# A change to a kernel

A Trainium2 kernel in Tile for eight cores. Each change is traced through the code before it is run; then its result is given, and at the end why.

## The inputs

From the reference program:

~~~python
D_MODEL = 1024
BATCH = 1
SEQ = 2048
DEPTH = 1
D_MIX = D_MODEL
A_WIDTH = D_MIX // 2
A_GROUPS = 4
A_CH = A_WIDTH // A_GROUPS
CHUNK = 128
SB_WIDTH = D_MIX - A_WIDTH
SB_HEADS = 8
SB_HEAD_DIM = SB_WIDTH // SB_HEADS
QBLK = 128
IN_WIDTH = 2 * A_WIDTH + 3 * SB_WIDTH
MEM_LEN = 256
X_HEADS = 4
X_HEAD_DIM = D_MODEL // X_HEADS
N_GROUPS = 4
EXPERTS_PER_GROUP = 8
N_EXPERTS = N_GROUPS * EXPERTS_PER_GROUP
TOP_K = 2
D_EXPERT = D_MODEL // 2
MOE_BLOCK = 128
EPS = 1e-6
kernel_name = "hybrid_gmlp_stickbreak_hiermoe_trunk"
_drawn_inputs = setup_float32
def setup_float32(seed: int = 0) -> dict:
    key = jax.random.key(0)
    ks = jax.random.split(key, 32)
    f32 = jnp.float32
    n = lambda k, shape, s: jax.random.normal(k, shape, f32) * s
    gain = lambda k, shape: 1.0 + 0.05 * jax.random.normal(k, shape, f32)
    L, D = DEPTH, D_MODEL
    return {
        "x": jax.random.normal(ks[0], (BATCH, SEQ, D), f32),
        "mem": jax.random.normal(ks[1], (BATCH, MEM_LEN, D), f32),
        "norm_mix": gain(ks[2], (L, D)),
        "w_in": n(ks[3], (L, D, IN_WIDTH), D ** -0.5),
        "v_norm": gain(ks[4], (L, A_GROUPS, A_CH)),
        "w_spatial": n(ks[5], (L, A_GROUPS, CHUNK, CHUNK), CHUNK ** -0.5),
        "b_spatial": gain(ks[6], (L, A_GROUPS, CHUNK)),
        "out_norm_a": gain(ks[7], (L, A_WIDTH)),
        "out_norm_b": gain(ks[8], (L, SB_WIDTH)),
        "w_out": n(ks[9], (L, D_MIX, D), D_MIX ** -0.5),
        "norm_cross": gain(ks[10], (L, D)),
        "norm_mem": gain(ks[11], (L, D)),
        "w_xq": n(ks[12], (L, D, D), D ** -0.5),
        "w_xk": n(ks[13], (L, D, D), D ** -0.5),
        "w_xv": n(ks[14], (L, D, D), D ** -0.5),
        "w_xo": n(ks[15], (L, D, D), D ** -0.5),
        "norm_moe": gain(ks[16], (L, D)),
        "w_group": n(ks[17], (L, D, N_GROUPS), D ** -0.5),
        "b_group": n(ks[18], (L, N_GROUPS), 0.01),
        "w_router": n(ks[19], (L, D, N_EXPERTS), D ** -0.5),
        "b_router": n(ks[20], (L, N_EXPERTS), 0.01),
        "w1": n(ks[21], (L, N_EXPERTS, D, D_EXPERT), D ** -0.5),
        "w3": n(ks[22], (L, N_EXPERTS, D, D_EXPERT), D ** -0.5),
        "w2": n(ks[23], (L, N_EXPERTS, D_EXPERT, D), D_EXPERT ** -0.5),
        "norm_final": gain(ks[24], (D,)),
    }
def setup_float32(seed=0):
    import zlib
    import numpy as np
    out = dict(_drawn_inputs(seed))
    spreads = {}
    factors = {'norm_cross': 5.245,
     'norm_mem': 4.79,
     'b_group': 33.108,
     'b_router': 33.081,
     'norm_moe': 5.006}
    for name, (base, spread) in spreads.items():
        noise = np.random.default_rng([zlib.crc32(name.encode()), seed]).standard_normal(out[name].shape)
        drawn = base * np.exp(spread * noise) if base else spread * noise
        out[name] = __import__('jax').numpy.asarray(drawn.astype(out[name].dtype))
    for name, factor in factors.items():
        out[name] = (out[name] * factor).astype(out[name].dtype)
    return out
def setup_inputs():
    return {k: jnp.asarray(v).astype(jnp.bfloat16) for k, v in setup_float32(0).items()}
~~~

## The kernel

This version passes the check below. Parts that the changes do not touch are left out, as marked.

~~~python
import numpy as np
from contextlib import ExitStack
import ml_dtypes
# ... lines 4 to 9 stand in the diff
    tile_mesh_einops_device,
)
BF = mybir.dt.bfloat16
F32 = mybir.dt.float32
F16 = mybir.dt.float16
U32 = mybir.dt.uint32
AF = mybir.ActivationFunctionType
OP = mybir.AluOpType
AX = mybir.AxisListType
G8 = [list(range(8))]
EPS = 1e-6
# ... lines 21 to 26 stand in the diff
def _consts():
    i = np.arange(128)
    eye = np.eye(128, dtype=np.float32)
    maskneg = np.where(i[None, :] >= i[:, None], -1.0e6, 0.0).astype(np.float32)
    ustrict = (i[:, None] < i[None, :]).astype(np.float32)
    ones = np.ones((128, 128), np.float32)
    dshift = (i[:, None] == i[None, :] - 1).astype(np.float32) - eye
    ecarry = np.zeros((128, 128), np.float32)
    ecarry[127, 0] = 1.0
# ... lines 36 to 42 stand in the diff
    nc = tc.nc
    pid = nc.partition_id()
    out = outs[0]
    mm = nc.tensor.matmul
    vec, act, pool = nc.vector, nc.scalar, nc.gpsimd
    es = ExitStack()
    const = es.enter_context(tc.sbuf_pool(name="const", bufs=1))
    psum = es.enter_context(tc.psum_pool(name="psum", bufs=2))
    small = es.enter_context(tc.sbuf_pool(name="small", bufs=2))
    midb = es.enter_context(tc.sbuf_pool(name="midb", bufs=1))
    slots = es.enter_context(tc.sbuf_pool(name="slots", bufs=1, reuse_waits="tile"))
    def ps_z(dt=F32, n=1024):
        return psum.tile([128, n], dt, name="z", tag="z")
    def ps_tp(dt=F32):
        return psum.tile([128, 512 if dt == F32 else 1024], dt, name="tp", tag="tp")
    def ps_acc():
        return psum.tile([128, 512], F32, name="acc", tag="acc")
    def slot(name, tag, pl=None):
        return (pl or slots).tile([128, 8, D], BF, name=name, tag=tag)
    def brow(pl, name, src, n):
        t = pl.tile([128, n], BF, name=name)
        nc.sync.dma_start(t[:], src.to_broadcast([128, n]))
        return t
    attn = ExitStack()
    at = attn.enter_context(tc.sbuf_pool(name="attn", bufs=1))
    gm = ExitStack()
    gp = gm.enter_context(tc.sbuf_pool(name="gmlp", bufs=1))
    early = ExitStack()
    ep = early.enter_context(tc.sbuf_pool(name="early", bufs=1))
    xo = midb.tile([128, 2, D], BF, name="xo")
    memt = gp.tile([128, 2, D], BF, name="memt")
    wqkv = ep.tile([128, 8, 192], BF, name="wqkv")
# ... lines 75 to 81 stand in the diff
    for j in range(3):
        nc.sync.dma_start(
            wqkv[:, :, 64 * j : 64 * j + 64],
            ins["w_in"][0, :, bass.ds(pid * 64 + (1024 + 512 * j), 64)].rearrange("(k p) c -> p k c", p=128),
        )
    grow = ep.tile([16, 128], BF, name="grow")
    nc.sync.dma_start(grow[0:8, :], ins["norm_mix"][0, :].rearrange("(a b) -> a b", a=8))
# ... lines 89 to 95 stand in the diff
    idh = const.tile([128, 128], F16, name="idh")
# ... lines 97 to 103 stand in the diff
        t = small.tile([128, 16], F32, name="rstd_t")
        vec.tensor_scalar(t[:, 0:width], ss_ap, 1.0 / n, EPS, op0=OP.mult, op1=OP.add)
        pool.tensor_tensor(out_ap, t[:, 0:width], mhalf[:, 0:width], op=OP.pow)
    xT = [gp.tile([128, 8, 128], BF, name=f"xT{t}") for t in range(2)]
    junk = gp.tile([128, D], BF, name="junk")
    st4 = small.tile([128, 4], F32, name="st4")
    rr4 = small.tile([128, 4], F32, name="rr4")
    xg = [ep.tile([128, 8, 8, 128], BF, name=f"xg{t}") for t in range(2)]
    rs = ep.tile([128, 8, 2], F32, name="rs")
    for t in range(2):
        tp = ps_tp(BF)
        for k in range(8):
            nc.tensor.transpose(tp[:, k * 128 : k * 128 + 128], xo[:, t, k * 128 : k * 128 + 128], idb)
        vec.tensor_copy(xT[t][:].rearrange("p k n -> p (k n)"), tp[:])
    for t in range(2):
        act.activation(junk[:], xo[:, t], AF.Square, accum_out=st4[:, t : t + 1])
    for t in range(2):
        act.activation(junk[:], memt[:, t], AF.Square, accum_out=st4[:, 2 + t : 3 + t])
    rstd(rr4[:, 0:2], st4[:, 0:2], D, 2)
    rstd(rr4[:, 2:4], st4[:, 2:4], D, 2)
    AGP = "R p f -> S p R f"
    with tc.collective(replica_groups=G8, shared_outs=[xg[0][:], rs[:], xg[1][:]], sems=3) as cc:
        flat = lambda a: a[:].rearrange("p r k n -> p r (k n)")
        i0 = cc.remote_dma_broadcast_einops(
            flat(xg[0]), xT[0][:].rearrange("p k n -> p (k n)"), remote_sem=cc.sems[0], repeat=AGP
        )
        i1 = cc.remote_dma_broadcast_einops(rs[:], rr4[:, 0:2], remote_sem=cc.sems[1], repeat=AGP)
        i2 = cc.remote_dma_broadcast_einops(
            flat(xg[1]), xT[1][:].rearrange("p k n -> p (k n)"), remote_sem=cc.sems[2], repeat=AGP
        )
        cc.wait_inc(cc.sems[0], i0, acquire=[xg[0][:]])
        cc.wait_inc(cc.sems[1], i1, acquire=[rs[:]])
        cc.wait_inc(cc.sems[2], i2, acquire=[xg[1][:]])
    gtp = ps_tp(BF)
    nc.tensor.transpose(gtp[:, 0:12], grow[0:12, :], idb[0:12, 0:12])
    gT = const.tile([128, 12], F32, name="gT")
    vec.tensor_copy(gT[:], gtp[:, 0:12])
    qa = at.tile([128, S], F16, name="qa")
    ka = at.tile([128, S], F16, name="ka")
    kl = at.tile([128, S], F16, name="kl")
    v2 = at.tile([128, 16, 128], F16, name="v2")
    dv2 = at.tile([128, 16, 128], F16, name="dv2")
    yb = midb.tile([128, 16, 64], F32, name="yb")
    ybr = midb.tile([128, 8, 128], F32, name="ybr")
    yTh = midb.tile([128, 8, 256], BF, name="yTh")
    yTl = midb.tile([128, 8, 256], F16, name="yTl")
    kv = midb.tile([128, 8, 1024], F16, name="kv")
# ... lines 151 to 205 left out
    def attention(aw):
        P = []
# ... lines 208 to 214 left out
        def A(p):
# ... lines 216 to 228 left out
        def B(i):
            p = P[i]
            w = p["w"]
            tt = aw.tile([128, 1024], F32, name="tt", bufs=4)
# ... lines 233 to 238 left out
        def C(p, i):
            w = p["w"]
            nb = w // 128
# ... lines 242 to 245 left out
                nc.tensor.transpose(ph[:, j * 128 : j * 128 + 128], hv(p["tt"][:, j * 128 : j * 128 + 128]), idb)
            act.copy(th[:, 0:w], ph[:, 0:w])
            pl = ps_tp(F16)
# ... lines 249 to 293 left out
        act.activation(o, src, AF.Square, accum_out=st[:, c0 : c0 + 1])
    def row_rstd(srcs, n, junk, tag):
        st = small.tile([128, 4], F32, name="st_" + tag)
        rr = small.tile([128, 4], F32, name="rr_" + tag)
        for j, s_ in enumerate(srcs):
            sumsq(s_, st, j, junk)
        rstd(rr[:, 0 : len(srcs)], st[:, 0 : len(srcs)], n, len(srcs))
        return rr
    def split_T(src, lo, hi_dst, lo_dst, n=8, lo_eng=None, ev=(None, None)):
# ... lines 303 to 355 left out
    def gmlp(gp):
# ... lines 357 to 360 left out
        for t in range(2):
            ts_ = slice(t * 128, t * 128 + 128)
            for n in range(2):
                ns = slice(n * 512, n * 512 + 512)
# ... lines 365 to 406 left out
        for t in range(2):
            ya.append(gp.tile([128, 512], F32, name=f"ya{t}", tag=f"vl{t}x", bufs=1))
# ... lines 409 to 427 left out
        for t in range(2):
            ts_ = slice(t * 128, t * 128 + 128)
            tph, tpl = ps_tp(BF), ps_tp(F16)
            for k in range(4):
                ks = slice(k * 128, k * 128 + 128)
                nc.tensor.transpose(tph[:, ks], hv(ya[t][:, ks]), idb)
            for k in range(4):
                ks = slice(k * 128, k * 128 + 128)
                nc.tensor.transpose(tpl[:, ks], vl[t][:, ks], idh[:])
            act.copy(yTh[:, 0:4, ts_], tph[:, 0:512].rearrange("p (k m) -> p k m", k=4))
            vec.tensor_copy(yTl[:, 0:4, ts_], tpl[:, 0:512].rearrange("p (k m) -> p k m", k=4))
            yield
    def zipgen(main, other):
        alive = True
        for _ in main:
            if alive:
                alive = next(other, 0) is None
        while alive:
            alive = next(other, 0) is None
# ... lines 447 to 452 left out
    vec.tensor_tensor(w32[:], wqkv[:], gT[:, 0:8].unsqueeze(2).to_broadcast([128, 8, 192]), op=OP.mult)
    act.copy(wh[:], w32[:])
    vec.tensor_tensor(wl[:], w32[:], wh[:], op=OP.subtract)
    for _ in mk:
        pass
    for t, h in ((0, 0), (0, 1), (1, 0), (1, 1)):
        for _ in stage_a(t, h):
            pass
        if (t, h) == (0, 0):
            dep = xg[1][0:1, 0, 0, 0:1]
            act.copy(g_mix[0:1, 0:1], dep)
            nc.sync.dma_start(g_mix[:], ins["norm_mix"][0:1, :].to_broadcast([128, D]))
            load_late(wuv, ins["w_in"][0, :, 0:1024], dep)
            act.copy(wsn[0:1, 0, 0:1], dep)
            nc.sync.dma_start(wsn[:], ins["w_spatial"][0].rearrange("g t s -> t g s"))
            nc.sync.dma_start(g_vn[:], ins["v_norm"][0:1].rearrange("o g c -> o (g c)").to_broadcast([128, 512]))
            nc.sync.dma_start(g_oa[:], ins["out_norm_a"][0:1, :].to_broadcast([128, 512]))
            load_late(wo, ins["w_out"][0], dep)
    h1T()
    for c in range(4):
        delta_v(c)
    tile_mesh_allgather_device(tc, kv[:], kvs[:].rearrange("p a b -> p (a b)"), AGP, replica_groups=G8)
# ... lines 475 to 486 stand in the diff
        zipgen(attention(aw), gmlp(aw))
    if dbg:
        dbg("yb", yb[:])
    tile_mesh_alltoall_device(tc, ybr[:], yb[:].rearrange("p (s t) d -> p s (t d)", s=8), replica_groups=G8)
    awx.close()
    wxq = wxq_box[0]
    gm.close()
    attn.close()
    slots2 = es.enter_context(tc.sbuf_pool(name="slots2", bufs=1, reuse_waits="tile"))
    mid = es.enter_context(tc.sbuf_pool(name="mid", bufs=1, reuse_waits="tile"))
    cst = ExitStack()
    cp = cst.enter_context(tc.sbuf_pool(name="cp", bufs=1, reuse_waits="tile"))
    wxo = slot("wxo", "s2", slots2)
    g_ob = brow(cp, "g_ob", ins["out_norm_b"][0:1, :], 512)
    g_cr = brow(cp, "g_cr", ins["norm_cross"][0:1, :], D)
    g_moe = brow(cp, "g_moe", ins["norm_moe"][0:1, :], D)
    g_fin = brow(mid, "g_fin", ins["norm_final"][:].unsqueeze(0), D)
    wr = cp.tile([128, 8, 36], BF, name="wr")
    nc.sync.dma_start(wr[:, :, 0:4], ins["w_group"][0].rearrange("(k p) c -> p k c", p=128))
    nc.sync.dma_start(wr[:, :, 4:36], ins["w_router"][0].rearrange("(k p) c -> p k c", p=128))
    br = cp.tile([128, 36], BF, name="br")
    nc.sync.dma_start(br[:, 0:4], ins["b_group"][0:1, :].to_broadcast([128, 4]))
# ... lines 509 to 523 stand in the diff
            w2s[g + j] = t[:, j]
    T2 = range(2)
    tsl = [slice(t * 128, t * 128 + 128) for t in T2]
    lo = [cp.tile([128, D], F16, name=f"lo{t}") for t in T2]
    nat = [cp.tile([128, D], F32, name=f"nat{t}") for t in T2]
    aTh = cp.tile([128, 8, 256], BF, name="aTh")
    aTl = cp.tile([128, 8, 256], F16, name="aTl")
    x1 = cp.tile([128, 2, D], F32, name="x1")
    x2 = mid.tile([128, 2, D], F32, name="x2")
    h3b = mid.tile([128, 2, D], BF, name="h3b")
    def proj_mm(p, hi, lw, w, t, k0, k1):
        for k in range(k0, k1):
            for n in range(2):
                ns = slice(n * 512, n * 512 + 512)
                mm(p[:, ns], hi[:, k, tsl[t]], w[:, k, ns], start=(k == 0), stop=False)
                mm(p[:, ns], lw[:, k, tsl[t]], w[:, k, ns], start=False, stop=(k == 7))
    po = []
    for t in T2:
        p = ps_z()
        proj_mm(p, yTh, yTl, wo, t, 0, 4)
        po.append(p)
    for t in T2:
        src = ybr[:, :, t * 64 : t * 64 + 64]
        rr = row_rstd([src], 512, lo[t], "yb%d" % t)
        vec.scalar_tensor_tensor(
            nat[t][:, 0:512].rearrange("p (h d) -> p h d", h=8),
            src,
            rr[:, 0:1],
            g_ob[:].rearrange("p (h d) -> p h d", h=8),
            op0=OP.mult,
            op1=OP.mult,
        )
        if t == 0:
            load_late(wxo, ins["w_xo"][0], ybr[0:1, 0, 0:1])
            load_w13(0, "s3", slots2)
            load_w13(1, "s4", slots2)
            load_w13(2, "s5", slots2)
        split_T(nat[t][:, 0:512], lo[t], yTh[:, 4:8, tsl[t]], yTl[:, 4:8, tsl[t]], n=4)
    for t in T2:
        proj_mm(po[t], yTh, yTl, wo, t, 4, 8)
# ... lines 564 to 570 stand in the diff
    ql = [cp.tile([128, D], F16, name=f"ql{t}") for t in T2]
    for t in T2:
        split_T(nat[t][:], lo[t], aTh[:, :, tsl[t]], aTl[:, :, tsl[t]])
    for t in T2:
        p = ps_z()
        for j in range(8):
            js = slice(j * 128, j * 128 + 128)
            for k in range(8):
                mm(p[:, js], wxq[:, k, js], aTh[:, k, tsl[t]], start=(k == 0), stop=False)
# ... lines 580 to 586 stand in the diff
            o = sp[:, h * 256 : h * 256 + 256]
            for c in range(2):
                j = 2 * h + c
                js = slice(j * 128, j * 128 + 128)
# ... lines 591 to 593 left out
        mxs = small.tile([128, 4], F32, name="mxs")
        sm = small.tile([128, 4], F32, name="sm")
        vec.reduce_max(mxs[:], sp[:].rearrange("p (h m) -> p h m", h=4), axis=AX.X)
        vec.tensor_scalar(mxs[:], mxs[:], -0.0625, None, op0=OP.mult)
        for h in range(4):
            hs = slice(h * 256, h * 256 + 256)
            act.activation(nat[t][:, hs], sp[:, hs], AF.Exp, bias=mxs[:, h : h + 1], scale=0.0625, accum_out=sm[:, h : h + 1])
        vec.reciprocal(sm[:], sm[:])
        vec.tensor_tensor(
            nat[t][:].rearrange("p (h m) -> p h m", h=4),
            nat[t][:].rearrange("p (h m) -> p h m", h=4),
            sm[:].unsqueeze(2).to_broadcast([128, 4, 256]),
            op=OP.mult,
        )
    for t in T2:
        split_T(nat[t][:], lo[t], aTh[:, :, tsl[t]], aTl[:, :, tsl[t]])
    for t in T2:
        p = ps_z()
        for j in range(8):
            js = slice(j * 128, j * 128 + 128)
# ... lines 614 to 620 left out
        act.copy(qh[t][:], p[:])
        vec.tensor_tensor(ql[t][:], p[:], qh[t][:], op=OP.subtract)
    H = nc.dram_tensor("Hall", [8, 2, 128, D], BF)
    ria = mid.tile([128, 8, 8], F32, name="ria")
    ri = mid.tile([128, 2, 4], F32, name="ri")
    for t in T2:
        p = ps_z()
        for k in range(8):
            ks = slice(k * 128, k * 128 + 128)
            for n in range(2):
                ns = slice(n * 512, n * 512 + 512)
                mm(p[:, ns], qh[t][:, ks], wxo[:, k, ns], start=(k == 0), stop=False)
                mm(p[:, ns], ql[t][:, ks], wxo[:, k, ns], start=False, stop=(k == 7))
        vec.tensor_tensor(x2[:, t], p[:], x1[:, t], op=OP.add)
# ... lines 635 to 641 stand in the diff
    vec.memset(lg[:], -1e30)
    for t in T2:
        split_T(nat[t][:], lo[t], aTh[:, :, tsl[t]], aTl[:, :, tsl[t]])
        p = ps_acc()
        for k in range(8):
            mm(p[:, 0:36], aTh[:, k, tsl[t]], wr[:, k], start=(k == 0), stop=False)
            mm(p[:, 0:36], aTl[:, k, tsl[t]], wr[:, k], start=False, stop=(k == 7))
        vec.tensor_tensor(lg[:, t, 0:4], p[:, 0:4], br[:, 0:4], op=OP.add)
        vec.tensor_tensor(lg[:, t, 8:40], p[:, 4:36], br[:, 4:36], op=OP.add)
# ... lines 651 to 714 stand in the diff
        for t in T2:
            cc.wait_inc(cc.sems[t], incs[t], acquire=[Hp[t]])
        cc.wait_inc(cc.sems[2], inc, acquire=[ria[:]])
# ... lines 718 to 866 stand in the diff
~~~

## The check

Each version is built for the chip and then run in the instruction-level simulator with its race detector on. The run must end, and the outputs must be finite and agree with the reference within bounds. A version can fail by a data race, a semaphore race, a deadlock, NaN or inf, wrong values, a read of memory that it has not written, or a refusal by the build. The simulator fills memory that was never written with NaN and refuses most reads of bytes that still belong to an earlier tile. Tile gives a tile its slot at its first write; tiles of one tag take their slots in the order in which the code first writes them, while other ready work may be reordered; a deadlock over slots is found when the kernel is built.

## Change 1, to the kernel above

~~~diff
--- before.py
+++ after.py
@@ -4,6 +4,7 @@
 import concourse.bass as bass
 import concourse.tile as tile
 from concourse import mybir
+from concourse.libnrt import PhysicalAddress, get_dma_mask_from_physical, logical_to_physical_core_id
 from concourse.kernels.custom_comms.mesh import (
     tile_mesh_allgather_device,
     tile_mesh_alltoall_device,
@@ -21,6 +22,12 @@
 S = 2048
 D = 1024
 CAP = 256
+ARMS = 512
+def _route(arm):
+    rank = arm.logical % 8
+    phys = [logical_to_physical_core_id(arm.logical - rank + r, arm.node_id_4, trn_type="TRN2") for r in range(8)]
+    pa = [PhysicalAddress.from_phys(p) for p in phys]
+    return rank, [(a.pnc, a.rid, get_dma_mask_from_physical(p, phys[0])) for a, p in zip(pa, phys)]
 def input_shard_spec():
     ax = ("core_a", "core_b", "hbm")
     return {"w_xk": (None, None, ax), "w_xv": (None, None, ax)}
@@ -36,7 +43,7 @@
     elast = np.zeros((128, 128), np.float32)
     elast[127, :] = 1.0
     causal_ts = (i[None, :] <= i[:, None]).astype(np.float32)
-    return np.concatenate([eye, ones, maskneg, ustrict, dshift, ecarry, elast, causal_ts], 1).astype(ml_dtypes.bfloat16)
+    return np.concatenate([eye, ones, maskneg, ustrict, dshift, ecarry, elast, causal_ts, ustrict - ones], 1).astype(ml_dtypes.bfloat16)
 def hv(ap):
     return ap.bitcast(BF).rearrange("p (n two) -> p n two", two=2)[:, :, 1]
 def kernel(tc, ins, outs, dbg=None):
@@ -75,7 +82,7 @@
     wxk = gp.tile([128, 8, 128], BF, name="wxk")
     wxv = gp.tile([128, 8, 128], BF, name="wxv")
     ctab = nc.inline_tensor(_consts(), name="ctab")
-    cb = const.tile([128, 8, 128], BF, name="cb")
+    cb = const.tile([128, 9, 128], BF, name="cb")
     nc.sync.dma_start(cb[:, 0:2], ctab[:, 0:256].rearrange("p (a b) -> p a b", a=2))
     for t in range(2):
         nc.sync.dma_start(xo[:, t], ins["x"][0, bass.ds(pid * 256 + t * 128, 128), :])
@@ -89,7 +96,7 @@
     nc.sync.dma_start(grow[8:12, :], ins["b_spatial"][0])
     nc.sync.dma_start(memt[:], ins["mem"][0].rearrange("(t p) d -> p t d", p=128))
     g_mem = brow(gp, "g_mem", ins["norm_mem"][0:1, :], D)
-    nc.sync.dma_start(cb[:, 2:8], ctab[:, 256:1024].rearrange("p (a b) -> p a b", a=6))
+    nc.sync.dma_start(cb[:, 2:9], ctab[:, 256:1152].rearrange("p (a b) -> p a b", a=7))
     nc.sync.dma_start(wxk[:], ins["w_xk"][0].rearrange("(k p) c -> p k c", p=128))
     nc.sync.dma_start(wxv[:], ins["w_xv"][0].rearrange("(k p) c -> p k c", p=128))
     cf = const.tile([128, 2, 128], F32, name="cf")
@@ -97,7 +104,7 @@
     vec.tensor_copy(cf[:], cb[:, 0:2])
     vec.tensor_copy(idh[:], cb[:, 0])
     idf, onesf = cf[:, 0], cf[:, 1]
-    idb, onesb, maskneg, ustr, dsh, ecar, elast, causal_ts = [cb[:, j] for j in range(8)]
+    idb, onesb, maskneg, ustr, dsh, ecar, elast, causal_ts, umone = [cb[:, j] for j in range(9)]
     mhalf = const.tile([128, 64], F32, name="mhalf")
     vec.memset(mhalf[:], -0.5)
     def rstd(out_ap, ss_ap, n, width):
@@ -475,12 +482,12 @@
     early.close()
     awx = ExitStack()
     aw = awx.enter_context(tc.sbuf_pool(name="attw", bufs=2, reuse_waits="tile"))
-    Yd = nc.dram_tensor("Yd", [S, D], BF)
-    Yr = nc.dram_tensor("Yr", [S, D], BF)
+    Yc = nc.dram_tensor("Yc", [1024, D], BF)
+    Yr = nc.dram_tensor("Yr", [1024, D], BF)
     zt = aw.tile([128, 256], BF, name="zt", bufs=1)
     pool.memzero(zt[:])
     nc.sync.dma_start(
-        Yd[:, :].rearrange("(p a) (b d) -> p (a b) d", p=128, b=4), zt[:].unsqueeze(1).to_broadcast([128, 64, 256])
+        Yc[:, :].rearrange("(p a) (b d) -> p (a b) d", p=128, b=4), zt[:].unsqueeze(1).to_broadcast([128, 32, 256])
     )
     E = mybir.EngineType
     with tc.manual_schedule(engines={E.PE, E.Activation, E.DVE, E.Pool}):
@@ -509,15 +516,16 @@
     nc.sync.dma_start(br[:, 4:36], ins["b_router"][0:1, :].to_broadcast([128, 32]))
     w13 = {}
     w2s = {}
-    def load_w13(g, tag, pl):
+    def load_w13(g, tag, pl, dep=None):
         t = pl.tile([128, 2, 8, 512], BF, name=f"w13_{g}", tag=tag)
         e = bass.ds(pid + 8 * g, 1)
-        act.copy(t[0:1, 0, 0, 0:1], ybr[0:1, 0, 0:1])
+        act.copy(t[0:1, 0, 0, 0:1], ybr[0:1, 0, 0:1] if dep is None else dep)
         nc.sync.dma_start(t[:, 0], ins["w1"][0, e].rearrange("o (k p) f -> p (o k) f", p=128))
         nc.sync.dma_start(t[:, 1], ins["w3"][0, e].rearrange("o (k p) f -> p (o k) f", p=128))
         w13[g] = t
     def load_w2(g, tag, pl):
         t = pl.tile([128, 2, 4, D], BF, name=f"w2_{g}", tag=tag)
+        act.copy(t[0:1, 0, 0, 0:1], ybr[0:1, 0, 0:1])
         for j in range(2):
             e = bass.ds(pid + 8 * (g + j), 1)
             nc.sync.dma_start(t[:, j], ins["w2"][0, e].rearrange("o (k p) f -> p (o k) f", p=128))
@@ -564,7 +572,7 @@
         vec.tensor_tensor(x1[:, t], po[t][:], xo[:, t], op=OP.add)
         rr = row_rstd([x1[:, t]], D, lo[t], "cr%d" % t)
         vec.scalar_tensor_tensor(nat[t][:], x1[:, t], rr[:, 0:1], g_cr[:], op0=OP.mult, op1=OP.mult)
-    load_w13(3, "s1", slots)
+    load_w2(0, "s1", slots)
     if dbg:
         dbg("x1", x1[:])
     qh = [cp.tile([128, D], F16, name=f"qh{t}") for t in T2]
@@ -580,7 +588,7 @@
                 mm(p[:, js], wxq[:, k, js], aTl[:, k, tsl[t]], start=False, stop=(k == 7))
         act.copy(qh[t][:], p[:])
         vec.tensor_tensor(ql[t][:], p[:], qh[t][:], op=OP.subtract)
-    load_w2(0, "s0", slots)
+    load_w2(2, "s0", slots)
     for t in T2:
         sp = ps_z()
         for h in range(4):
@@ -635,7 +643,6 @@
         rr = row_rstd([x2[:, t]], D, lo[t], "moe%d" % t)
         vec.scalar_tensor_tensor(nat[t][:], x2[:, t], rr[:, 0:1], g_moe[:], op0=OP.mult, op1=OP.mult)
         act.copy(h3b[:, t], nat[t][:])
-    load_w2(2, "s2", slots2)
     if dbg:
         dbg("x2", x2[:])
     lg = small.tile([128, 2, 40], F32, name="lg")
@@ -651,64 +658,68 @@
     itab = nc.inline_tensor(
         np.concatenate(
             [
-                np.tile(np.arange(32, dtype=np.float32)[None, :], (128, 1)),
-                (np.arange(128)[:, None] + 128 * np.arange(16)[None, :]).astype(np.float32),
+                np.tile(np.arange(32)[None, :], (128, 1)),
+                np.arange(128)[:, None] + 128 * np.arange(16)[None, :],
+                np.tile(128 * (np.arange(16)[None, :] // 2) + 1, (128, 1)),
             ],
             1,
-        ),
+        ).astype(np.float32),
         name="itab",
     )
-    it = const.tile([128, 48], F32, name="it")
-    nc.scalar.dma_start(it[:], itab[:, :])
+    it = mid.tile([128, 64], F32, name="it")
+    nc.sync.dma_start(it[:], itab[:, :])
+    own128 = it[:, 48:64]
     ctb = nc.inline_tensor((np.arange(8)[:, None] + 8 * np.arange(4)[None, :]).astype(np.float32), name="ctb")
-    cv = const.tile([128, 4], F32, name="cv")
-    nc.scalar.dma_start(cv[:], ctb[bass.ds(pid, 1), :].to_broadcast([128, 4]))
-    gix = mid.tile([128, 2, 2], F32, name="gix")
-    for t in range(2):
+    cv = mid.tile([128, 4], F32, name="cv")
+    nc.sync.dma_start(cv[:], ctb[bass.ds(pid, 1), :].to_broadcast([128, 4]))
+    itab2 = nc.inline_tensor(
+        np.concatenate([np.tile(np.arange(128)[None, :], (128, 1)), np.tile((np.arange(64) % 16 > 0)[None, :], (128, 1))], 1).astype(
+            np.float16
+        ),
+        name="itab2",
+    )
+    i2 = mid.tile([128, 192], F16, name="i2")
+    nc.sync.dma_start(i2[:], itab2[:, :])
+    iota128, rst = i2[:, 0:128], i2[:, 128:192]
+    gsel = mid.tile([128, 2], F32, name="gsel")
+    iota32, tid = it[:, 0:32], it[:, 32:48]
+    for t in T2:
         gm8 = small.tile([128, 8], F32, name="gm8")
         gi8 = small.tile([128, 8], U32, name="gi8")
-        gif = small.tile([128, 1], F32, name="gif")
-        nc.vector.max(gm8[:], lg[:, t, 0:8])
-        nc.vector.max_index(gi8[:], gm8[:], lg[:, t, 0:8])
-        nc.vector.tensor_copy(gif[:], gi8[:, 0:1])
+        vec.max(gm8[:], lg[:, t, 0:8])
+        vec.max_index(gi8[:], gm8[:], lg[:, t, 0:8])
+        vec.tensor_copy(gsel[:, t : t + 1], gi8[:, 0:1])
         ng = small.tile([128, 1], F32, name="ng")
         ge = small.tile([128, 8], F32, name="ge")
         gg = small.tile([128, 1], F32, name="gg")
-        nc.vector.tensor_scalar(ng[:], gm8[:, 0:1], -1.0, None, op0=OP.mult)
-        nc.scalar.activation(ge[:, 0:4], lg[:, t, 0:4], AF.Exp, bias=ng[:], accum_out=gg[:])
-        nc.vector.reciprocal(gg[:], gg[:])
         pen = small.tile([128, 4], F32, name="pen")
-        nc.vector.tensor_scalar(pen[:], it[:, 0:4], gif[:], None, op0=OP.is_equal)
-        nc.vector.tensor_scalar(pen[:], pen[:], -1.0, 1e30, op0=OP.add, op1=OP.mult)
+        vec.tensor_scalar(pen[:], iota32[:, 0:4], gsel[:, t : t + 1], None, op0=OP.is_equal)
+        vec.tensor_scalar(ng[:], gm8[:, 0:1], -1.0, None, op0=OP.mult)
+        vec.tensor_scalar(pen[:], pen[:], -1.0, 1e30, op0=OP.add, op1=OP.mult)
+        act.activation(ge[:, 0:4], lg[:, t, 0:4], AF.Exp, bias=ng[:], accum_out=gg[:])
         me = small.tile([128, 4, 8], F32, name="me")
-        nc.vector.tensor_tensor(
+        vec.tensor_tensor(
             me[:], lg[:, t, 8:40].rearrange("p (g e) -> p g e", g=4), pen[:].unsqueeze(2).to_broadcast([128, 4, 8]), op=OP.add
         )
         em8 = small.tile([128, 8], F32, name="em8")
         ei8 = small.tile([128, 8], U32, name="ei8")
         mef = me[:].rearrange("p g e -> p (g e)")
-        nc.vector.max(em8[:], mef)
-        nc.vector.max_index(ei8[:], em8[:], mef)
-        nc.vector.tensor_copy(ri[:, t, 0:2], ei8[:, 0:2])
+        vec.max(em8[:], mef)
         ee = small.tile([128, 1], F32, name="ee")
-        nc.scalar.activation(ee[:], em8[:, 0:1], AF.Exp, bias=em8[:, 1:2], scale=-1.0)
+        act.activation(ee[:], em8[:, 0:1], AF.Exp, bias=em8[:, 1:2], scale=-1.0)
+        vec.max_index(ei8[:], em8[:], mef)
+        vec.reciprocal(gg[:], gg[:])
+        vec.tensor_copy(ri[:, t, 0:2], ei8[:, 0:2])
         e1 = small.tile([128, 1], F32, name="e1")
-        nc.vector.tensor_scalar(e1[:], ee[:], 1.0, None, op0=OP.add)
-        nc.vector.reciprocal(e1[:], e1[:])
-        nc.vector.tensor_tensor(ri[:, t, 2:3], e1[:], gg[:], op=OP.mult)
-        nc.vector.tensor_tensor(ri[:, t, 3:4], ri[:, t, 2:3], ee[:], op=OP.mult)
-        nc.vector.tensor_scalar(gif[:], gif[:], -8.0, None, op0=OP.mult)
-        nc.vector.tensor_scalar(gix[:, t], ri[:, t, 0:2], gif[:], None, op0=OP.add)
-        nc.vector.tensor_scalar(gix[:, t], gix[:, t], 256.0, it[:, 32 + t : 33 + t], op0=OP.mult, op1=OP.add)
-    gixu = mid.tile([128, 2, 2], U32, name="gixu")
-    nc.vector.tensor_copy(gixu[:], gix[:])
+        vec.tensor_scalar(e1[:], ee[:], 1.0, None, op0=OP.add)
+        vec.reciprocal(e1[:], e1[:])
+        vec.tensor_tensor(ri[:, t, 2:3], e1[:], gg[:], op=OP.mult)
+        vec.tensor_tensor(ri[:, t, 3:4], ri[:, t, 2:3], ee[:], op=OP.mult)
     if dbg:
         dbg("ri", ri[:])
     Hp = [H[:, t].rearrange("r p f -> p r f") for t in T2]
     with tc.collective(replica_groups=G8, shared_outs=[Hp[0], Hp[1], ria[:]], sems=3) as cc:
-        incs = [
-            cc.remote_dma_broadcast_einops(Hp[t], h3b[:, t], remote_sem=cc.sems[t], repeat=AGP) for t in T2
-        ]
+        incs = [cc.remote_dma_broadcast_einops(Hp[t], h3b[:, t], remote_sem=cc.sems[t], repeat=AGP) for t in T2]
         inc = cc.remote_dma_broadcast_einops(
             ria[:], ri[:].rearrange("p a b -> p (a b)"), remote_sem=cc.sems[2], repeat=AGP
         )
@@ -718,149 +729,256 @@
     cst.close()
     xp = es.enter_context(tc.sbuf_pool(name="experts", bufs=1, reuse_waits="tile"))
     xw = es.enter_context(tc.sbuf_pool(name="xw", bufs=2, reuse_waits="tile"))
-    tabi = nc.inline_tensor(np.tile(np.arange(4 * CAP, dtype=np.float32)[None, :], (128, 1)), name="tabi")
-    iota = xp.tile([128, 4 * CAP], F16, name="iota")
-    nc.gpsimd.dma_start(iota[:], tabi[:, :])
+    load_w13(3, "s2", slots2, ria[0:1, 0, 0:1])
     R = ria[:].rearrange("p r (t f) -> p (r t) f", t=2)
-    m1 = xp.tile([128, 16, 4], F32, name="m1")
-    m2 = xp.tile([128, 16, 4], F32, name="m2")
-    cvb = cv[:].unsqueeze(1).to_broadcast([128, 16, 4])
-    b4 = lambda i: R[:, :, i : i + 1].to_broadcast([128, 16, 4])
-    nc.vector.tensor_tensor(m1[:], b4(0), cvb, op=OP.is_equal)
-    nc.vector.tensor_tensor(m2[:], b4(1), cvb, op=OP.is_equal)
-    ms = xp.tile([128, 16, 4], F32, name="ms")
-    msb = xp.tile([128, 16, 4], BF, name="msb")
-    nc.vector.tensor_tensor(ms[:], m1[:], m2[:], op=OP.add)
-    nc.vector.tensor_copy(msb[:], ms[:])
-    nc.vector.tensor_tensor(m1[:], m1[:], b4(2), op=OP.mult)
-    nc.vector.tensor_tensor(m2[:], m2[:], b4(3), op=OP.mult)
-    nc.vector.tensor_tensor(m1[:], m1[:], m2[:], op=OP.add)
+    V = [128, 4, 16]
+    cvb = cv[:].unsqueeze(2).to_broadcast(V)
+    rb4 = lambda i: R[:, :, i].unsqueeze(1).to_broadcast(V)
+    m1 = xp.tile(V, BF, name="m1")
+    m2 = xp.tile(V, BF, name="m2")
+    ms = xp.tile(V, BF, name="ms")
+    inc = xp.tile([128, 64], BF, name="inc")
+    msf = ms[:].rearrange("p a b -> p (a b)")
+    vec.tensor_tensor(m1[:], rb4(0), cvb, op=OP.is_equal)
+    vec.tensor_tensor(m2[:], rb4(1), cvb, op=OP.is_equal)
+    vec.tensor_tensor(ms[:], m1[:], m2[:], op=OP.add)
+    vec.tensor_tensor_scan(inc[:], rst, msf, 0.0, op0=OP.mult, op1=OP.add)
+    cnt = ps_acc()
+    mm(cnt[:, 0:64], umone, msf, start=True, stop=False)
+    mm(cnt[:, 0:64], onesb, inc[:], start=False, stop=True)
+    pos = xp.tile(V, F32, name="pos")
+    vec.tensor_copy(pos[:].rearrange("p a b -> p (a b)"), cnt[:, 0:64])
+    Hf = H[:, :, :, :].rearrange("r t p f -> (r t p) f")
     gt = xp.tile([128, 16], F32, name="gt")
-    nc.vector.reduce_sum(gt[:], m1[:], axis=AX.X)
-    pay = xp.tile([128, 16, 4], F16, name="pay")
-    nc.vector.memset(pay[:], 1.0)
-    nc.vector.tensor_copy(pay[:, :, 0], it[:, 32:48])
-    nc.vector.tensor_copy(pay[:, :, 1], gt[:])
-    nc.vector.tensor_tensor(pay[:, :, 2], gt[:], pay[:, :, 1], op=OP.subtract)
-    cnt = ps_acc()
-    msf = msb[:].rearrange("p a b -> p (a b)")
-    mm(cnt[:, 0:64], ustr, msf, start=True, stop=True)
-    mm(cnt[:, 64:128], onesb, msf, start=True, stop=True)
-    tot = xp.tile([128, 2, 16, 4], F32, name="tot")
-    nc.vector.tensor_copy(tot[:].rearrange("p a b c -> p (a b c)"), cnt[:, 0:128])
-    inc = xp.tile([128, 16, 4], F32, name="inc")
-    for g in range(4):
-        nc.vector.tensor_tensor_scan(inc[:, :, g], tot[:, 1, :, g], tot[:, 1, :, g], 0.0, op0=OP.add, op1=OP.bypass)
-    pos = xp.tile([128, 16, 4], F32, name="pos")
-    nc.vector.tensor_tensor(pos[:], inc[:], tot[:, 1], op=OP.subtract)
-    nc.vector.tensor_tensor(pos[:], pos[:], tot[:, 0], op=OP.add)
-    Hf = H[:, :, :, :].rearrange("r t p f -> (r t p) f")
-    def moe_round(shift):
-        lp = xw.tile([128, 16, 4], F32, name="lp")
-        a = xw.tile([128, 16, 4], F32, name="a")
-        if shift is None:
-            nc.vector.tensor_copy(lp[:], pos[:])
-        else:
-            nc.vector.tensor_scalar(lp[:], pos[:], shift, None, op0=OP.subtract)
-        nc.vector.tensor_scalar(a[:], lp[:], float(CAP), None, op0=OP.is_lt)
-        nc.vector.tensor_tensor(a[:], a[:], ms[:], op=OP.mult)
-        if shift is not None:
-            b = xw.tile([128, 16, 4], F32, name="b")
-            nc.vector.tensor_scalar(b[:], lp[:], 0.0, None, op0=OP.is_ge)
-            nc.vector.tensor_tensor(a[:], a[:], b[:], op=OP.mult)
-        for g in range(4):
-            nc.vector.tensor_scalar(lp[:, :, g], lp[:, :, g], float(CAP * g + 1), None, op0=OP.add)
-        nc.vector.tensor_tensor(a[:], a[:], lp[:], op=OP.mult)
-        slot_ = xw.tile([128, 16], F32, name="slot")
-        nc.vector.reduce_sum(slot_[:], a[:], axis=AX.X)
-        nc.vector.tensor_scalar(slot_[:], slot_[:], -1.0, None, op0=OP.add)
-        nb = 4 * CAP // 128
+    pay = xp.tile([128, 16, 3], F16, name="pay")
+    rank = xp.tile([128, 16], F32, name="rank")
+    rk2 = xp.tile([128, 16], F32, name="rk2")
+    def payload():
+        gm = xp.tile(V, F32, name="gm")
+        gn = xp.tile(V, F32, name="gn")
+        msum = xp.tile([128, 16], BF, name="msum")
+        mprev = xp.tile([128, 8, 2], BF, name="mprev")
+        msumf = xp.tile([128, 16], F32, name="msumf")
+        vec.reduce_sum(msumf[:], ms[:].rearrange("p g t -> p t g"), axis=AX.X)
+        vec.tensor_copy(msum[:], msumf[:])
+        vec.memset(mprev[:], 0.0)
+        vec.tensor_copy(mprev[:, :, 1], msum[:].rearrange("p (r t) -> p r t", t=2)[:, :, 0])
+        rp = ps_acc()
+        mm(rp[:, 0:16], ustr, msum[:], start=True, stop=False)
+        mm(rp[:, 0:16], onesb, mprev[:].rearrange("p r t -> p (r t)"), start=False, stop=True)
+        vec.tensor_tensor(gm[:], m1[:], rb4(2), op=OP.mult)
+        vec.tensor_tensor(gn[:], m2[:], rb4(3), op=OP.mult)
+        vec.tensor_tensor(gm[:], gm[:], gn[:], op=OP.add)
+        vec.reduce_sum(gt[:], gm[:].rearrange("p g t -> p t g"), axis=AX.X)
+        vec.tensor_copy(pay[:, :, 0], gt[:])
+        vec.tensor_tensor(pay[:, :, 1], gt[:], pay[:, :, 0], op=OP.subtract)
+        vec.tensor_copy(rank[:], rp[:, 0:16])
+        vec.tensor_tensor(rk2[:], rank[:], own128, op=OP.add)
+        vec.scalar_tensor_tensor(pay[:, :, 2], rank[:], 128.0, rk2[:], op0=OP.is_lt, op1=OP.mult)
+    def dispatch(pos, ms, before_pay=None):
+        pm = xw.tile(V, F32, name="pm", bufs=1)
+        P = xw.tile([128, 16], F32, name="P", bufs=1)
+        hb = xw.tile([128, 16], F32, name="hb", bufs=1)
+        vec.tensor_tensor(pm[:], pos[:], ms[:], op=OP.mult)
+        vec.reduce_sum(P[:], pm[:].rearrange("p g t -> p t g"), axis=AX.X)
+        vec.tensor_scalar(hb[:], P[:], 128.0, -128.0, op0=OP.is_ge, op1=OP.mult)
+        vec.tensor_tensor(P[:], P[:], hb[:], op=OP.add)
+        B = xw.tile([128, 16, 128], F16, name="B", bufs=1)
+        A = xw.tile([128, 16, 4, 2], F16, name="A", bufs=1)
+        A2 = xw.tile(V, F16, name="A2", bufs=1)
+        gt_ = lambda a: a.rearrange("p t g -> p g t")
+        vec.scalar_tensor_tensor(gt_(A[:, :, :, 0]), pos[:], 128.0, ms[:], op0=OP.is_lt, op1=OP.mult)
+        vec.scalar_tensor_tensor(A2[:], pos[:], 256.0, ms[:], op0=OP.is_lt, op1=OP.mult)
+        vec.tensor_tensor(gt_(A[:, :, :, 1]), A2[:], gt_(A[:, :, :, 0]), op=OP.subtract)
+        Aid = xw.tile([128, 16, 8], F16, name="Aid", bufs=1)
+        Af = A[:].rearrange("p t g h -> p t (g h)")
+        vec.tensor_tensor(Aid[:], Af, tid.unsqueeze(2).to_broadcast([128, 16, 8]), op=OP.mult)
         ip = ps_acc()
-        zr = xw.tile([128, 4 * nb], F16, name="zr")
-        vec.memset(zr[:], 0.0)
-        mm(ip[:, 0 : 4 * nb], idh[:], zr[:], start=True, stop=False)
-        for q in range(8):
-            sel = xw.tile([128, 2, 4 * CAP], F16, name="sel", bufs=3)
-            for tt in range(2):
-                t = 2 * q + tt
-                eng = nc.gpsimd if t % 4 == 3 else nc.vector
-                eng.tensor_scalar(sel[:, tt], iota[:], slot_[:, t : t + 1], None, op0=OP.is_equal)
-            for b in range(nb):
-                for tt in range(2):
-                    t = 2 * q + tt
-                    mm(ip[:, b * 4 : b * 4 + 4], sel[:, tt, b * 128 : b * 128 + 128], pay[:, t], start=False, stop=(t == 15 and b == nb - 1))
-        inf = xw.tile([128, nb, 4], F32, name="inf")
-        nc.vector.tensor_copy(inf[:].rearrange("p a b -> p (a b)"), ip[:, 0 : nb * 4])
-        gi = xw.tile([128, nb], U32, name="gi")
-        si = xw.tile([128, nb], U32, name="si")
-        gw = xw.tile([128, nb], F32, name="gw")
-        sf = xw.tile([128, nb], F32, name="sf")
-        nc.vector.tensor_copy(gi[:], inf[:, :, 0])
-        nc.vector.tensor_scalar(sf[:], inf[:, :, 3], -4096.0, 4096.0, op0=OP.mult, op1=OP.add)
-        nc.vector.tensor_tensor(si[:], sf[:], inf[:, :, 0], op=OP.add)
-        nc.vector.tensor_tensor(gw[:], inf[:, :, 1], inf[:, :, 2], op=OP.add)
-        for g in range(4):
+        for t in range(16):
+            vec.tensor_scalar(B[:, t], iota128, P[:, t : t + 1], None, op0=OP.is_equal)
+            mm(ip[:, 0:8], B[:, t], Aid[:, t], start=(t == 0), stop=(t == 15))
+        gi = xw.tile([128, 8], U32, name="gi", bufs=1)
+        vec.tensor_copy(gi[:], ip[:, 0:8])
+        if before_pay:
+            before_pay()
+        Ap = xw.tile([128, 16, 8, 3], F16, name="Ap", bufs=1)
+        vec.tensor_tensor(
+            Ap[:],
+            Af.unsqueeze(3).to_broadcast([128, 16, 8, 3]),
+            pay[:].unsqueeze(2).to_broadcast([128, 16, 8, 3]),
+            op=OP.mult,
+        )
+        ip2 = ps_acc()
+        for t in range(16):
+            mm(ip2[:, 0:24], B[:, t], Ap[:, t].rearrange("p b v -> p (b v)"), start=(t == 0), stop=(t == 15))
+        inf = xw.tile([128, 8, 3], F32, name="inf", bufs=1)
+        vec.tensor_copy(inf[:].rearrange("p a b -> p (a b)"), ip2[:, 0:24])
+        gw = xw.tile([128, 8], F32, name="gw", bufs=1)
+        sf = xw.tile([128, 8], F32, name="sf", bufs=1)
+        si = xw.tile([128, 8], U32, name="si", bufs=1)
+        vec.tensor_tensor(gw[:], inf[:, :, 0], inf[:, :, 1], op=OP.add)
+        vec.tensor_scalar(sf[:], inf[:, :, 2], 0.0, 8193.0, op0=OP.is_equal, op1=OP.mult)
+        vec.tensor_tensor(sf[:], sf[:], inf[:, :, 2], op=OP.add)
+        vec.tensor_scalar(si[:], sf[:], -1.0, None, op0=OP.add)
+        return gi, gw, si
+    def experts(gi, info, dst, bound):
+        xgs = []
+        for blk in range(8):
+            xg_ = xw.tile([128, D], BF, name="xgr", bufs=4)
+            pool.indirect_dma_start(
+                out=xg_[:], out_offset=None, in_=Hf, in_offset=bass.IndirectOffsetOnAxis(ap=gi[:, blk : blk + 1], axis=0)
+            )
+            xgs.append(xg_)
+            if blk % 2 == 0:
+                continue
+            g = blk // 2
             xeT = xw.tile([128, 8, CAP], BF, name="xeT")
-            for b in range(CAP // 128):
-                blk = g * (CAP // 128) + b
-                xg = xw.tile([128, D], BF, name="xg", bufs=4)
-                nc.gpsimd.indirect_dma_start(
-                    out=xg[:], out_offset=None, in_=Hf, in_offset=bass.IndirectOffsetOnAxis(ap=gi[:, blk : blk + 1], axis=0)
-                )
+            for b in range(2):
                 tp = ps_tp(BF)
                 for k in range(8):
-                    nc.tensor.transpose(tp[:, k * 128 : k * 128 + 128], xg[:, k * 128 : k * 128 + 128], idb)
-                nc.vector.tensor_copy(xeT[:, :, b * 128 : b * 128 + 128], tp[:].rearrange("p (k n) -> p k n", k=8))
+                    nc.tensor.transpose(tp[:, k * 128 : k * 128 + 128], xgs[2 * g + b][:, k * 128 : k * 128 + 128], idb)
+                vec.tensor_copy(xeT[:, :, b * 128 : b * 128 + 128], tp[:].rearrange("p (k n) -> p k n", k=8))
             aT = xw.tile([128, 4, CAP], BF, name="aT")
             for f in range(4):
+                fs = slice(f * 128, f * 128 + 128)
                 p = ps_acc()
                 for k in range(8):
-                    mm(p[:, 0:CAP], w13[g][:, 0, k, f * 128 : f * 128 + 128], xeT[:, k], start=(k == 0), stop=(k == 7))
+                    mm(p[:, 0:CAP], w13[g][:, 0, k, fs], xeT[:, k], start=(k == 0), stop=(k == 7))
                 p2 = ps_acc()
                 for k in range(8):
-                    mm(p2[:, 0:CAP], w13[g][:, 1, k, f * 128 : f * 128 + 128], xeT[:, k], start=(k == 0), stop=(k == 7))
+                    mm(p2[:, 0:CAP], w13[g][:, 1, k, fs], xeT[:, k], start=(k == 0), stop=(k == 7))
                 sg = xw.tile([128, CAP], F32, name="sg")
-                nc.scalar.activation(sg[:], p[:, 0:CAP], AF.Silu)
-                nc.vector.tensor_tensor(aT[:, f], p2[:, 0:CAP], sg[:], op=OP.mult)
-            for b in range(CAP // 128):
-                blk = g * (CAP // 128) + b
+                act.activation(sg[:], p[:, 0:CAP], AF.Silu)
+                vec.tensor_tensor(aT[:, f], p2[:, 0:CAP], sg[:], op=OP.mult)
+            if g == 0:
+                gw, si = info()
+            for b in range(2):
+                bk = 2 * g + b
                 yp = ps_z()
                 for n in range(2):
+                    ns = slice(n * 512, n * 512 + 512)
                     for f in range(4):
-                        mm(yp[:, n * 512 : n * 512 + 512], aT[:, f, b * 128 : b * 128 + 128], w2s[g][:, f, n * 512 : n * 512 + 512], start=(f == 0), stop=(f == 3))
-                yo = xw.tile([128, D], BF, name="yo", bufs=3)
-                nc.scalar.activation(yo[:], yp[:], AF.Copy, scale=gw[:, blk : blk + 1])
-                nc.gpsimd.indirect_dma_start(
-                    out=Yd[:, :],
-                    out_offset=bass.IndirectOffsetOnAxis(ap=si[:, blk : blk + 1], axis=0),
+                        mm(yp[:, ns], aT[:, f, b * 128 : b * 128 + 128], w2s[g][:, f, ns], start=(f == 0), stop=(f == 3))
+                yo = xw.tile([128, D], BF, name="yo")
+                act.activation(yo[:, 0:512], yp[:, 0:512], AF.Copy, scale=gw[:, bk : bk + 1])
+                vec.tensor_scalar(yo[:, 512:1024], yp[:, 512:1024], gw[:, bk : bk + 1], None, op0=OP.mult)
+                pool.indirect_dma_start(
+                    out=dst[:, :],
+                    out_offset=bass.IndirectOffsetOnAxis(ap=si[:, bk : bk + 1], axis=0),
                     in_=yo[:],
                     in_offset=None,
-                    bounds_check=S - 1,
+                    bounds_check=bound,
                     oob_is_err=False,
                 )
-    moe_round(None)
-    tile_mesh_alltoall_device(
-        tc, Yr[:, :].flatten(), Yd[:, :].flatten(), "R (S c) -> S (R c)", replica_groups=G8
-    )
-    mo = xp.tile([128, 2, 2, D], BF, name="mo")
-    x3 = x2
+    gix = mid.tile([128, 2, 2], U32, name="gix")
+    gdn = mid.tile([128, 2, 2], U32, name="gdn")
+    flag = mid.tile([128, 1], mybir.dt.int32, name="flag")
+    def return_index():
+        ec = xp.tile([128, 2, 2], F32, name="ec")
+        oh = xp.tile([128, 2, 2, 8], BF, name="oh")
+        s8 = xp.tile([128, 2, 8], BF, name="s8")
+        pr = xp.tile([128, 2, 8], F32, name="pr8")
+        ohp = xp.tile([128, 2, 2, 8], F32, name="ohp")
+        rk = xp.tile([128, 2, 2], F32, name="rk")
+        g2 = gsel[:].unsqueeze(2).to_broadcast([128, 2, 2])
+        vec.scalar_tensor_tensor(ec[:], g2, -8.0, ri[:, :, 0:2], op0=OP.mult, op1=OP.add)
+        vec.tensor_tensor(
+            oh[:],
+            ec[:].unsqueeze(3).to_broadcast([128, 2, 2, 8]),
+            iota32[:, 0:8].unsqueeze(1).unsqueeze(1).to_broadcast([128, 2, 2, 8]),
+            op=OP.is_equal,
+        )
+        vec.tensor_tensor(s8[:], oh[:, :, 0], oh[:, :, 1], op=OP.add)
+        rp = ps_acc()
+        mm(rp[:, 0:16], ustr, s8[:].rearrange("p a b -> p (a b)"), start=True, stop=False)
+        mm(rp[:, 8:16], onesb, s8[:, 0], start=False, stop=True)
+        vec.tensor_copy(pr[:].rearrange("p a b -> p (a b)"), rp[:, 0:16])
+        vec.tensor_tensor(ohp[:], oh[:], pr[:].unsqueeze(2).to_broadcast([128, 2, 2, 8]), op=OP.mult)
+        vec.reduce_sum(rk[:], ohp[:], axis=AX.X)
+        vec.scalar_tensor_tensor(rk[:], ec[:], 128.0, rk[:], op0=OP.mult, op1=OP.add)
+        vec.tensor_scalar(gix[:], rk[:], 1023.0, None, op0=OP.min)
+        vec.scalar_tensor_tensor(
+            gdn[:], ec[:], 256.0, it[:, 32:34].unsqueeze(2).to_broadcast([128, 2, 2]), op0=OP.mult, op1=OP.add
+        )
+        oa_ = xp.tile([128, 16, 32], BF, name="oh_a")
+        ob_ = xp.tile([128, 16, 32], BF, name="oh_b")
+        i32 = iota32.unsqueeze(1).to_broadcast([128, 16, 32])
+        for k, o in ((0, oa_), (1, ob_)):
+            vec.tensor_tensor(o[:], R[:, :, k : k + 1].to_broadcast([128, 16, 32]), i32, op=OP.is_equal)
+        vec.tensor_tensor(oa_[:], oa_[:], ob_[:], op=OP.add)
+        cp_ = ps_acc()
+        mm(cp_[:], onesb, oa_[:].rearrange("p a b -> p (a b)"), start=True, stop=True)
+        cs = xp.tile([128, 16, 32], F32, name="cs")
+        vec.tensor_copy(cs[:].rearrange("p a b -> p (a b)"), cp_[:])
+        ce = xp.tile([128, 32], F32, name="ce")
+        vec.reduce_sum(ce[:], cs[:].rearrange("p t e -> p e t"), axis=AX.X)
+        cw = xp.tile([128, 8, 32], F32, name="cw")
+        c2 = cs[:].rearrange("p (r t) e -> p r t e", t=2)
+        vec.tensor_tensor(cw[:], c2[:, :, 0], c2[:, :, 1], op=OP.add)
+        cq = xp.tile([128, 8, 8], F32, name="cq")
+        vec.reduce_sum(cq[:], cw[:].rearrange("p r (g c) -> p r c g", g=4), axis=AX.X)
+        mx2 = xp.tile([128, 2], F32, name="mx2")
+        vec.reduce_max(mx2[:, 0:1], ce[:], axis=AX.X)
+        vec.reduce_max(mx2[:, 1:2], cq[:].rearrange("p a b -> p (a b)"), axis=AX.X)
+        vec.scalar_tensor_tensor(flag[:], mx2[:, 1:2], 2.0, mx2[:, 0:1], op0=OP.mult, op1=OP.max)
+    got = {}
+    gi, gw, si = dispatch(pos, ms, payload)
+    def info():
+        return_index()
+        return gw, si
+    experts(gi, info, Yc, 1023)
+    tile_mesh_alltoall_device(tc, Yr[:, :].flatten(), Yc[:, :].flatten(), "R (S c) -> S (R c)", replica_groups=G8)
     of = mid.tile([128, 2, D], BF, name="of", tag="h3b")
-    for t in range(2):
+    oa = [slot(f"oa{t}", f"s{3 + t}", slots2) for t in T2]
+    outv = out[0].rearrange("(r t p) d -> p r t d", r=8, t=2)
+    def combine(src, idx, t, x3):
+        mo = xw.tile([128, 2, D], BF, name="mo")
         for j in range(2):
-            nc.gpsimd.indirect_dma_start(
-                out=mo[:, t, j], out_offset=None, in_=Yr[:, :], in_offset=bass.IndirectOffsetOnAxis(ap=gixu[:, t, j : j + 1], axis=0)
+            pool.indirect_dma_start(
+                out=mo[:, j], out_offset=None, in_=src[:, :], in_offset=bass.IndirectOffsetOnAxis(ap=idx[:, t, j : j + 1], axis=0)
             )
-        nc.vector.tensor_tensor(x3[:, t], x2[:, t], mo[:, t, 0], op=OP.add)
-        nc.vector.tensor_tensor(x3[:, t], x3[:, t], mo[:, t, 1], op=OP.add)
-    for t in range(2):
-        rr = row_rstd([x3[:, t]], D, mo[:, t, 0], "fin")
-        vec.scalar_tensor_tensor(of[:, t], x3[:, t], rr[:, 0:1], g_fin[:], op0=OP.mult, op1=OP.mult)
-    oa = [slot(f"oa{j}", f"s{j}") for j in range(2)]
-    for t in range(2):
-        tile_mesh_allgather_device(
-            tc, oa[t][:], of[:, t], "R p f -> S p R f", replica_groups=G8
-        )
+        vec.tensor_tensor(x3, x2[:, t], mo[:, 0], op=OP.add)
+        vec.tensor_tensor(x3, x3, mo[:, 1], op=OP.add)
+        rr = row_rstd([x3], D, mo[:, 0], "fin%d" % t)
+        vec.scalar_tensor_tensor(of[:, t], x3, rr[:, 0:1], g_fin[:], op0=OP.mult, op1=OP.mult)
+    x3 = [xw.tile([128, D], F32, name="x3", tag="xeT") for t in T2]
+    for t in T2:
+        combine(Yr, gix, t, x3[t][:])
+    with tc.collective(replica_groups=G8, shared_outs=[oa[0][:], oa[1][:]], sems=2) as cc:
+        for t in T2:
+            for arm in tc.SwitchCoreId([mybir.EngineType.Pool], n=ARMS):
+                r, peers = _route(arm)
+                cc.remote_dma(
+                    oa[t][:, r], of[:, t], remote_sem=cc.sems[t], pid=peers[0][0], routing_id=peers[0][1], dma_engine_mask=peers[r][2]
+                )
+                if r == 0:
+                    cc.wait_inc(cc.sems[t], sum(bin(m).count("1") for _, _, m in peers), acquire=[oa[t][:]])
+            nc.sync.dma_start(outv[:, :, t], oa[t][:])
+    mval = nc.values_load(flag[0:1, 0:1])
+    with tc.If(mval > 256):
+        Yd = nc.dram_tensor("Yd", [S, D], BF)
+        Yq = nc.dram_tensor("Yq", [S, D], BF)
+        zz = xw.tile([128, 256], BF, name="zz", bufs=1)
+        vec.memset(zz[:], 0.0)
         nc.sync.dma_start(
-            out[0].rearrange("(r t p) d -> p r t d", r=8, t=2)[:, :, t], oa[t][:]
-        )
+            Yd[:, :].rearrange("(p a) (b d) -> p (a b) d", p=128, b=4), zz[:].unsqueeze(1).to_broadcast([128, 64, 256])
+        )
+        for g in range(2):
+            load_w13(g, f"s{3 + g}", slots2, zz[0:1, 0:1])
+        vec.tensor_scalar(pay[:, :, 2], tid, 1.0, None, op0=OP.add)
+        for r in range(8):
+            with tc.If(mval > 256 * r):
+                pr_ = xw.tile(V, F32, name="pr_", bufs=1)
+                mr_ = xw.tile(V, BF, name="mr_", bufs=1)
+                vec.tensor_scalar(pr_[:], pos[:], -256.0 * r, None, op0=OP.add)
+                vec.scalar_tensor_tensor(mr_[:], pr_[:], 0.0, ms[:], op0=OP.is_ge, op1=OP.mult)
+                gi_, gw_, si_ = dispatch(pr_, mr_)
+                experts(gi_, lambda: (gw_, si_), Yd, S - 1)
+        tile_mesh_alltoall_device(tc, Yq[:, :].flatten(), Yd[:, :].flatten(), "R (S c) -> S (R c)", replica_groups=G8)
+        oa = [slot(f"ob{t}", f"s{3 + t}", slots2) for t in T2]
+        for t in T2:
+            x3 = xw.tile([128, D], F32, name="x3", tag="xeT")
+            combine(Yq, gdn, t, x3[:])
+            tile_mesh_allgather_device(tc, oa[t][:], of[:, t], AGP, replica_groups=G8)
+            nc.sync.dma_start(outv[:, :, t], oa[t][:])
     es.close()
~~~

### Trace

1. Hunks in order.
 - Import, `ARMS` and `_route`: the rank, the peers and the DMA masks of each core.
 - `_consts` gains `ustrict - ones`; `cb` grows from 8 to 9 blocks, and `umone` is block 8.
 - `Yd`/`Yr` of 2048 rows become `Yc`/`Yr` of 1024 rows.
 - `load_w13` takes a `dep`, and `load_w2` gets an Activation touch. Tags: s1 takes w2_0, s0 takes w2_2, s2 takes w13_3.
 - Router: `it` and `cv` move to `mid`; `i2` and `gsel` are new.
 - Dispatch, experts, return index, combine and the final gather are rewritten, and a fallback under `tc.If` is added.

2. Constants. The table is 9×128 = 1152 columns. `cb[:, 0:2]` takes 0:256 and `cb[:, 2:9]` takes 256:1152, which is a=7. The unpack reads `range(9)`, so `umone` is written before use. Growth is 256 bytes per partition in `const`, while `it` and `cv` leave it. Small.

3. Yc zeroing. 1024 rows over p=128 give a=8; with b=4 the view is [128, 32, 256], which matches the broadcast. Every row is written, so the exchange reads no fresh DRAM.

4. Weight slots. Each tile is 16 KiB per partition: 2·8·512·2 bytes for w13 and 2·4·1024·2 for w2. `load_w2(0, "s1", slots)` stands where w13_3 stood, and `load_w2(2, "s0", slots)` where w2_0 stood, after the `wxq` matmuls. `load_w13(3, "s2", ...)` comes after the `wxo` matmuls. `w2s` gets keys 0,1 and 2,3; `w13` gets 0..3. Could the added Activation touch wait on something issued after it? Its slot's previous readers are matmuls traced earlier, so no cycle forms.

5. Router. `it` has 32+16+16 = 64 columns: `iota32`, `tid` (p+128t) and `own128` (128·(t//2)+1). `gsel[:, t]` is written by the copy from `gi8` before `pen` reads it. The later reader in `return_index` is still inside `mid`. `gg` is summed by the Activation before the reciprocal, a dependency that Tile tracks.

6. Positions. A token's two experts lie in one group, and core c owns c+8g, so `ms` has at most one 1 per token on a core. With column order (g,t), `rst` is 0 at columns 0, 16, 32, 48, so the scan restarts per expert. At t=0, `onesb`ᵀ·inc minus ones·ms is 0, and the strict triangle adds the earlier partitions. At t=15 it gives the total of tiles 0..14 plus the earlier partitions. `inc` is at most 16, exact in bf16. The `reduce_sum` outputs are F32. Whether the builder objects to a bf16 scan output is not stated; no printed line refuses it.

7. Selection matmuls. For pos 200: `hb` = -128, P = 72, A[...,0]=0, A[...,1]=1, so block 2g+1, row 72. For ms=0, P=0 and A=0. `Aid` reaches 2047, exact in fp16. The 16 matmuls run with start at t=0 and stop at t=15, on columns 0:8, later 0:24, of an `acc` bank. `rp` from `payload` comes after `ip` has been copied; two `acc` slots suffice. PSUM totals z 4 + tp 2 + acc 2 = 8 banks. The Trainium skill says the first matmul clears the written bits over its bank; no second open group shares that bank.

8. Return rows. Rank is `ustr`·msum plus the first tile's total for the odd tile. `pay[...,2]` is at most 1024, exact in fp16. An empty slot gives 0 → 8193 → 8192, above 1023, so the scatter skips it. A first token of source 0 gives 1 → row 0. On the receiver, `gix` = 128·ec + rank, with the second matmul adding only on 8:16, i.e. tile 1. The two ranks agree. `min 1023` bounds the gather.

9. Operands. `Ap` reads `pay` as (16, stride-0 8, 3), three free dimensions. `ohp` is alike. GpSimd touches only SBUF and DRAM. `yo` is evacuated by Activation from columns 0:512 and Vector from 512:1024, which are two different banks, so the bank-collision rule holds.

10. Expert loop. blk=0 gathers only; blk=1 runs g=0 and calls `info`; blk=7 runs g=3. `xgr` has 4 buffers and each pair is consumed at the odd block. Each `w13[g]` and `w2s[g]` exists. `gw, si` are bound before `info` runs.

11. Tail slots. `x3` F32 [128,1024] is 4 KiB, the size of `xeT`; two live tiles, two buffers. `oa0`/`oa1` take s3/s4 after w13_0/w13_1. `of` takes h3b's slot after its broadcasts.

12. Final gather. `cc.remote_dma(oa[t][:, r], of[:, t], ..., pid=peers[0][0], ...)` addresses rank 0 from every rank, over r = 0..7, filling all eight slices of rank 0's `oa[t]`. `if r == 0: cc.wait_inc(...)` waits for the summed mask bits of all senders. Each t has its own semaphore, so increments of t=1 cannot meet the wait of t=0.

13. Do ranks 1..7 read something unfilled? `nc.sync.dma_start(outv[:, :, t], oa[t][:])` stands outside the arm loop, so they store an `oa` nobody sent to them. Their `out` is not the result unless only rank 0's copy is taken. The slice is declared in `shared_outs`, which hands it to the collective, and the old bytes are finite weights. Whether the simulator counts those bytes as the earlier tile's, and which core's output is compared, no printed line decides. This remains open and is the main risk.

14. Fallback. `flag` is max(2·pair count, expert count), compared with 256, so pair > 128 or expert > 256. All partitions and cores compute the same value from `ria`, so a collective under `tc.If` is entered by all or none. The previous version ran one round of 256 rows per expert and passed, so expert overflow is unlikely; a mean of 64 per pair stays well below 128. If taken, s3/s4 are reloaded with w13_0/w13_1, `pay` col 2 becomes tid+1 ≤ 2048, and `Yd` is zeroed first.

15. Weighing. Indices, ranks, slots, banks and the semaphore count close. The riskiest new access is the store of `oa` on ranks 1..7. For rank 0 it is closed by `cc.wait_inc(..., acquire=[oa[t][:]])`; for the others only the `shared_outs` declaration speaks. The whole tail is built around rank 0's copy, so a pass is somewhat more likely than not, with a stale read as the alternative.

Verdict before the run: it passes the check (chance of passing: 57 in 100).

### Result

The version read memory that it had not written, or went out of bounds.

~~~text
concourse.bass_interp.WorkerFailure: Worker process crashed during simulation: 2 (exit code 1), 3 (exit code 1), 5 (exit code 1), 6 (exit code 1), 7 (exit code 1), 8 (exit code 1)
Worker 2 raised RuntimeError: Attempt to read data for sbuf tensor oa0_3736 (id: 388) accessed memory that's potentially conflicting with
- w13_0_2124 (line 520, id: 246)
(The other workers' errors are in this exception's `raised`, and on stderr.)
~~~

## Trying a fix

Step 13 found it: worker 2's store `nc.sync.dma_start(outv[:, :, t], oa[t][:])` reads `oa0_3736` (id 388), whose s3 bytes still belong to `w13_0_2124` (id 246), because only rank 0 receives. The store must run on rank 0 alone, behind its wait, on the Pool queue of that arm.

~~~diff
--- before.py
+++ after.py
@@ -954,5 +954,5 @@
                 if r == 0:
                     cc.wait_inc(cc.sems[t], sum(bin(m).count("1") for _, _, m in peers), acquire=[oa[t][:]])
-            nc.sync.dma_start(outv[:, :, t], oa[t][:])
+                    pool.dma_start(outv[:, :, t], oa[t][:])
     mval = nc.values_load(flag[0:1, 0:1])
     with tc.If(mval > 256):
~~~

Ranks 1 to 7 no longer read `oa`, and rank 0's store waits for that arm's announced count. Pool on rank 0 may wait there before its t=1 send, but no peer's t=0 send needs that send, so no cycle forms. The risks are a local DMA inside an arm, a wrong count hidden so far, and a check that reads `out` of the other ranks, which now stays unwritten. A pass is somewhat likelier than a failure. Chance of passing: 60 in 100.

The patched version passed the check.

The run confirms that confining the store to rank 0's arm closes the refused read, and that the check does not need `out` of ranks 1 to 7; the patched version was not run on a chip. The patch cures the fault. It adds an order: on rank 0 the Pool queue meets the t=0 store, which waits for all arrivals, before its own t=1 send. The fallback's store needs no mending, since an allgather fills every core there.

## Why change 1 failed

The rule is the check's own, stated before the run: most reads of bytes that still belong to an earlier tile are refused, and this store's read is one of them. Before the change `tile_mesh_allgather_device` filled `oa[t]` on every core, so the unconditional store was sound everywhere. `acquire=[oa[t][:]]` orders later accesses on a core that declares it; it fills nothing.

On a chip (not run) ranks 1 to 7 of the failing version would write old weight bytes to their own `out`; the rank-0 result is unaffected by their store.

The trace in hindsight. Step 13 reached the exact place and then left it open: whether the bytes count as the earlier tile's, "no printed line decides". The check's text decided it. The tags s3 and s4, noted in step 11, held `w13_0` and `w13_1`. Step 13 let `shared_outs` stand as a possible cover, though no write reaches those bytes on ranks 1 to 7. Step 15 then priced a certain read as a mere alternative.

Step 12's "waits" is loose: as called here, `wait_inc` executes nothing by itself; it makes this core's later accesses of `oa[t]` wait. Step 14 rested the fallback on probability, not on a count. Step 13's "Their `out` is not the result unless only rank 0's copy is taken" has the condition reversed: their `out` can be disregarded only if rank 0's copy alone is taken. The patched version leaves their `out` unwritten by this gather and passes. Step 15's claim that the slots close does not cover the store's read of the bytes in s3 and s4 on ranks 1 to 7, where nothing has written `oa[t]`.

To carry over. When a gather to all cores becomes a send to one core, check that every read of the destination runs on a core where those bytes have been written, by the send or by the core itself; elsewhere the tile's slot may still hold its previous owner's bytes.
